# A change to a kernel

A Trainium2 kernel in Tile for eight cores. Each change is traced through the code before it is run; then its result is given, and at the end why.

## The inputs

From the reference program:

~~~python
D_MODEL = 2048
BATCH = 1
SEQ = 256
DEPTH = 1
SSM_WIDTH = D_MODEL // 2
SSM_GROUP = 16
SSM_GROUPS = SSM_WIDTH // SSM_GROUP
SSM_STATE = 64
DT_MIN = 0.001
DT_MAX = 0.1
ATTN_HEADS = 8
HEAD_DIM = 128
ATTN_WIDTH = ATTN_HEADS * HEAD_DIM
MOBA_BLOCK = 256
MOBA_TOPK = 3
Q_BLOCK = 128
REL_BUCKETS = 32
REL_MAX_DIST = 128
D_FF = 4 * D_MODEL
N_MOD = 6
EPS = 1e-6
NEG_INF = -1e30
IN_WIDTH = SSM_WIDTH + 3 * ATTN_WIDTH + 2 * D_MODEL
kernel_name = "hybrid_s5_moba_gated_block"
~~~

The reference program's inputs, by name, type and shape, before any split over the cores:

~~~text
x: bfloat16 [1, 256, 2048]
c: bfloat16 [1, 2048]
rel_bias: bfloat16 [32, 8]
w_ada: bfloat16 [1, 2048, 12288]
b_ada: bfloat16 [1, 12288]
norm_mix_g: bfloat16 [1, 2048]
w_in: bfloat16 [1, 2048, 8192]
ssm_a_re: bfloat16 [1, 64, 64]
ssm_a_im: bfloat16 [1, 64, 64]
ssm_log_dt: bfloat16 [1, 64]
ssm_b_re: bfloat16 [1, 64, 64, 16]
ssm_b_im: bfloat16 [1, 64, 64, 16]
ssm_c_re: bfloat16 [1, 64, 16, 64]
ssm_c_im: bfloat16 [1, 64, 16, 64]
ssm_d: bfloat16 [1, 1024]
w_glu: bfloat16 [1, 1024, 1024]
b_glu: bfloat16 [1, 1024]
w_proj_ssm: bfloat16 [1, 1024, 2048]
w_proj_attn: bfloat16 [1, 1024, 2048]
w_out: bfloat16 [1, 2048, 2048]
norm_mlp_g: bfloat16 [1, 2048]
w_ff1: bfloat16 [1, 2048, 8192]
w_ff2: bfloat16 [1, 8192, 2048]
norm_final_g: bfloat16 [2048]
~~~

## The kernel

This version passes the check below.

~~~python
import math
import numpy as np
import concourse.bass as bass
import concourse.tile as tile
from concourse.replica_groups import get_cc_xor_peer_info
from concourse import mybir
BF = mybir.dt.bfloat16
F16 = mybir.dt.float16
F32 = mybir.dt.float32
AF = mybir.ActivationFunctionType
OP = mybir.AluOpType
AX = mybir.AxisListType
GROUPS = [list(range(8))]
ALL = ("core_a", "core_b", "hbm")
EPS = 1e-6
MAGIC = 12582912.0
NB = 383
def input_shard_spec():
    return {
        "norm_mix_g": (None, ALL),
        "norm_mlp_g": (None, ALL),
        "ssm_a_re": (None, ALL, None),
        "ssm_a_im": (None, ALL, None),
        "ssm_log_dt": (None, ALL),
        "ssm_b_re": (None, ALL, None, None),
        "ssm_b_im": (None, ALL, None, None),
        "ssm_c_re": (None, ALL, None, None),
        "ssm_c_im": (None, ALL, None, None),
        "ssm_d": (None, ALL),
        "w_glu": (None, None, ALL),
        "b_glu": (None, ALL),
        "w_proj_ssm": (None, None, ALL),
        "w_proj_attn": (None, None, ALL),
        "w_out": (None, None, ALL),
        "w_ff1": (None, None, ALL),
        "w_ff2": (None, ALL, None),
    }
def _consts():
    import ml_dtypes
    parts = {}
    cols = []
    pos = 0
    def put(name, arr):
        nonlocal pos
        full = np.zeros((128, arr.shape[1]), np.float32)
        full[: arr.shape[0]] = arr
        parts[name] = (pos, arr.shape[1])
        cols.append(full)
        pos += arr.shape[1]
    p = np.arange(128)
    put("maskc", (p[:, None] // 16 == np.arange(8)[None, :]).astype(np.float32))
    ms = np.zeros((128, 4, 8), np.float32)
    for s in range(4):
        for i in range(128):
            ms[i, s, 2 * s + i // 64] = 1.0
    put("masks", ms.reshape(128, 32))
    put("mtok", (p[:, None] % 32 == p[None, :] % 32).astype(np.float32))
    rel = np.arange(256)
    nf = np.maximum(rel, 1).astype(np.float32)
    large = 16 + (np.log(nf / np.float32(16)) / np.float32(math.log(8)) * np.float32(16)).astype(np.int32)
    bucket = np.where(rel < 16, rel, np.minimum(large, 31))
    e = np.zeros((33, NB), np.float32)
    for n in range(NB):
        if n <= 255:
            e[bucket[255 - n], n] = 1.0
        else:
            e[32, n] = -1e30
    put("onehot", e)
    return np.concatenate(cols, axis=1).astype(ml_dtypes.bfloat16), parts
def kernel(tc: tile.TileContext, ins: dict, outs: list) -> None:
    from contextlib import ExitStack
    nc = tc.nc
    V, S, G, PE = nc.vector, nc.scalar, nc.gpsimd, nc.tensor
    carr, cpos = _consts()
    csplit = cpos["mtok"][0]
    cdram = nc.inline_tensor(carr, name="kconsts")
    wdram = nc.dram_tensor("bias_rows", [1, 384], BF)
    with ExitStack() as st:
        P = st.enter_context(tc.sbuf_pool(name="keep", bufs=1))
        PS = st.enter_context(tc.psum_pool(name="ps", bufs=1))
        def T(shape, dt=BF, name=None, **kw):
            return P.tile(shape, dt, name=name, **kw)
        def mmt(shape, dt=F32, name="mm"):
            return PS.tile(shape, dt, name=name, tag="mm", bufs=5)
        def tpt(shape, dt=BF, name="tp"):
            return PS.tile(shape, dt, name=name, tag="tp", bufs=2)
        misc = PS.tile([128, 512], F32, name="misc")
        modps = misc[:, 0:24].rearrange("p (m e) -> p m e", e=2)
        aall = T([128, 8, 4], F32, "aall")
        yall = T([128, 8, 256], BF, "yall")
        attall = T([128, 8, 256], BF, "attall")
        ysall = T([128, 8, 256], BF, "ysall")
        mall = T([128, 2, 8, 256], BF, "mall")
        x1all = T([128, 2, 8, 257], BF, "x1all")
        sxall = T([128, 8, 4], F32, "sxall")
        xrall = T([128, 8, 64], BF, "xrall")
        g2all = T([128, 8, 2], F32, "g2all")
        yv = yall[:].rearrange("p r f -> p (r f)").rearrange("p (h r f) -> p h r f", h=2, r=8)
        attv = attall[:].rearrange("p r f -> p (r f)").rearrange("p (h r f) -> p h r f", h=2, r=8)
        peer = T([128, 3, 256], F16, "peer")
        sall = T([128, 8, 2], BF, "sall")
        finall = x1all[:].rearrange("p h r f -> p (h r f)")[:, 0 : 8 * 512].rearrange("p (r f) -> p r f", r=8)
        dsts = {
            "a": aall[:],
            "y": yall[:],
            "att": attall[:],
            "ys": ysall[:],
            "m0": mall[:, 0],
            "m1": mall[:, 1],
            "x0": x1all[:, 0, :, 0:256],
            "x1": x1all[:, 1, :, 0:256],
            "s": sxall[:],
            "xr": xrall[:],
            "g2": g2all[:],
            "r0": yv[:, 0],
            "r1": yv[:, 1],
            "r2": attv[:, 0],
            "r3": attv[:, 1],
            "f0": finall[:, :, 0:256],
            "f2": finall[:, :, 256:384],
            "f3": finall[:, :, 384:512],
            "fs": sall[:],
            "q": peer[:, 0],
            "k": peer[:, 1],
            "v": peer[:, 2],
        }
        names = list(dsts)
        cc = st.enter_context(
            tc.collective(replica_groups=GROUPS, shared_outs=[dsts[n] for n in names[:11] + ["fs", "q", "k", "v"]], sems=len(names))
        )
        st.enter_context(tc.manual_schedule())
        def xchg(n, src, pat, key, wait=True):
            dst, sem = dsts[n], cc.sems[names.index(n)]
            inc = cc.remote_dma_broadcast_einops(dst, src, remote_sem=sem, **{key: pat})
            waits = [(sem, inc, dst)]
            if wait:
                receive(waits)
            return waits
        def receive(waits):
            for sem, inc, dst in waits:
                cc.wait_inc(sem, inc, acquire=[dst])
        def gather(n, src, wait=True):
            return xchg(n, src, "R p f -> S p R f", "repeat", wait)
        def scatter(n, src):
            xchg(n, src, "R p S f -> S p R f", "rearrange")
        def swap(n, halves):
            dst, sem = dsts[n], cc.sems[names.index(n)]
            for arm in tc.SwitchCoreId([mybir.EngineType.Pool], n=128):
                to = get_cc_xor_peer_info(arm.logical, 1)
                cc.remote_dma(
                    dst,
                    halves[1 - arm.logical % 2],
                    remote_sem=sem,
                    pid=to.peer_pid,
                    routing_id=to.peer_routing_id,
                    dma_engine_mask=to.peer_dma_mask,
                )
            cc.wait_inc(sem, 16, acquire=[dst])
        issued = []
        depth = [5]
        fences = T([1, 16], F32, "fences")
        held = []
        def fence():
            fence.n = getattr(fence, "n", -1) + 1
            return G.memset(fences[0:1, fence.n : fence.n + 1], 0.0)
        def hold(inst):
            held.append(inst)
        def load(out, in_, free=False):
            d = nc.sync.dma_start(out=out, in_=in_)
            while held:
                tc.add_manual_dep(
                    d.ins,
                    held.pop().ins.name,
                    mybir.DependencyInfo(mybir.DependencyClass.Sync, mybir.DependencyReason.DATA),
                    reason="after the exchange",
                )
            if not free and len(issued) >= depth[0]:
                tc.add_manual_dep(
                    d.ins,
                    issued[-depth[0]].ins.name,
                    mybir.DependencyInfo(mybir.DependencyClass.Sync, mybir.DependencyReason.DATA),
                    reason="stream order",
                )
            issued.append(d)
            return d
        def load_k(t, src, nk, step=4, **kw):
            for k in range(0, nk, step):
                load(t[:, k : k + step], src[:, k : k + step], **kw)
        win_src = ins["w_in"][0].rearrange("(k p) n -> p k n", p=128)
        f1src = ins["w_ff1"][0].rearrange("(k p) n -> p k n", p=128)
        f2src = ins["w_ff2"][0].rearrange("(k p) (j h c) -> p k j h c", p=128, j=4, h=2)
        ada, wp, wg, wpj, wf1, wf2 = {}, {}, {}, {}, {}, {}
        def load_ada(m, lo=0, hi=16, **kw):
            if m not in ada:
                ada[m] = P.tile([128, 16, 256], BF, name=f"ada{m}", tag="R8", bufs=4)
            src = wada_src[:, :, bass.ds(pid * 256 + m * 2048, 256)]
            for k in range(lo, hi, 4):
                load(ada[m][:, k : k + 4], src[:, k : k + 4], **kw)
        def own_k(k):
            return bass.ds(hb * 8 + k, 4) if k < 8 else bass.ds(16 - hb * 8 + (k - 8) - 8, 4)
        def load_wp(s):
            if s == 0:
                wp[s] = P.tile([128, 16, 128], BF, name=f"wp{s}", tag="W4", bufs=4)
                for k in range(0, 16, 4):
                    load(wp[s][:, k : k + 4], win_src[:, own_k(k), bass.ds(pid * 128, 128)])
            else:
                wp[s] = P.tile([128, 8, 256], BF, name=f"wp{s}", tag="W4", bufs=4)
                for k in range(0, 8, 4):
                    load(wp[s][:, k : k + 4], win_src[:, own_k(k), bass.ds((pid >> 1) * 256 + s * 1024, 256)])
        def load_wg(s):
            wg[s] = T([128, 16, 256], BF, f"wg{s}", tag=("A8", "E8")[s])
            for k in range(0, 16, 4):
                load(wg[s][:, k : k + 4], win_src[:, own_k(k), bass.ds(pid * 256 + 4096 + s * 2048, 256)])
        def load_pj(name, src):
            wpj[name] = P.tile([128, 8, 256], BF, name=name, tag="W4", bufs=4)
            load_k(wpj[name], src.rearrange("(k p) n -> p k n", p=128), 8)
        def load_wf1(h):
            if h < 2:
                t = T([128, 16, 256], BF, f"wf1_{h}", tag=("X8", "A8")[h])
                wf1[h] = t[:]
            else:
                if h == 2:
                    load.pair = T([128, 2, 16, 256], BF, "wf1_23", tag="C16")
                wf1[h] = load.pair[:, h - 2]
            load_k(wf1[h], f1src[:, :, h * 256 : (h + 1) * 256], 16)
        def load_wf2(h, j):
            if j % 2 == 0:
                t = P.tile([128, 2, 8, 256], BF, name=f"wf2_{h}_{j}", tag="R8", bufs=4)
                wf2[h, j], wf2[h, j + 1] = t[:, 0], t[:, 1]
            load_k(wf2[h, j], f2src[:, :, j, h], 8)
        sp = nc.sync
        rowsc = T([16, 128], BF, "rowsc")
        S.dma_start(out=rowsc[:], in_=ins["c"][0].rearrange("(k p) -> k p", p=128))
        identt, anti, timet = (T([128, n], BF, nm) for n, nm in ((128, "identt"), (128, "anti"), (256, "time")))
        ones128 = T([128, 128], BF, "ones128")
        G.memset(ones128[:], 1.0)
        G.affine_select(identt[:], ones128[:], [[-1, 128]], OP.is_equal, 0.0, base=0, channel_multiplier=1)
        ident = identt[:]
        xin = T([128, 2, 2048], BF, "xin", tag="A8")
        def load_x(q, b, **kw):
            load(
                xin[:, b, q * 1024 : (q + 1) * 1024],
                ins["x"][0, b * 128 : (b + 1) * 128, q * 1024 : (q + 1) * 1024],
                **kw,
            )
        for q in range(2):
            for b in range(2):
                load_x(q, b, free=True)
        rowsB = T([8, 128], BF, "rowsB")
        rowsD = T([4, 128], BF, "rowsD")
        ldt = T([4, 2], BF, "ldt")
        cnat = T([128, 2, 64], BF, "cnat")
        bnat = T([128, 2, 4, 16], BF, "bnat")
        rowsA = T([14, 128], BF, "rowsA")
        G.dma_start(out=ldt[:], in_=ins["ssm_log_dt"][0].rearrange("(s l) -> s l", l=2))
        G.dma_start(out=rowsB[0:4, :], in_=ins["ssm_a_re"][0].rearrange("(s l) n -> s (l n)", l=2))
        G.dma_start(out=rowsB[4:8, :], in_=ins["ssm_a_im"][0].rearrange("(s l) n -> s (l n)", l=2))
        cb = T([128, carr.shape[1]], BF, "cb")
        G.dma_start(out=cb[:, 0:csplit], in_=cdram[:, 0:csplit])
        S.dma_start(out=rowsA[12:14, :], in_=ins["norm_mix_g"][0].rearrange("(j p) -> j p", p=128))
        half = T([128, 2], F32, "half")
        V.memset(half[:], -0.5)
        actw = T([128, 1], F32, "actw")
        S.activation(actw[:], half[:, 0:1], AF.Exp)
        G.affine_select(anti[:], ones128[:], [[1, 128]], OP.is_equal, 0.0, base=-127, channel_multiplier=1)
        G.iota(timet[:], [[1, 256]], base=0, channel_multiplier=0, allow_small_or_imprecise_dtypes=True)
        pid = nc.partition_id()
        hb = pid & 1
        wada_src = ins["w_ada"][0].rearrange("(k p) n -> p k n", p=128)
        load_ada(1, free=True)
        bada = ins["b_ada"][0].rearrange("(m f) -> m f", f=2048)
        for j in range(2):
            S.dma_start(out=rowsA[6 * j : 6 * j + 6, :], in_=bada[:, bass.ds(pid * 256 + j * 128, 128)])
        tbl = T([33, 1], BF, "tbl")
        V.memset(tbl[:], 1.0)
        sp.dma_start(out=tbl[0:32, :], in_=ins["rel_bias"][:, bass.ds(pid, 1)])
        sp.dma_start(out=rowsD[0:2, :], in_=ins["norm_mlp_g"][0].rearrange("(j p) -> j p", p=128))
        sp.dma_start(out=rowsD[2:3, :], in_=ins["b_glu"][:, :])
        sp.dma_start(out=rowsD[3:4, :], in_=ins["ssm_d"][:, :])
        load_ada(0)
        for i, n in enumerate(("ssm_b_re", "ssm_b_im")):
            G.dma_start(out=bnat[:, i], in_=ins[n][0].rearrange("(s l) n p -> (l n) s p", l=2))
        for i, n in enumerate(("ssm_c_re", "ssm_c_im")):
            G.dma_start(out=cnat[:, i], in_=ins[n][0].rearrange("g p n -> (g p) n"))
        load_wp(0)
        o33 = cpos["onehot"][0]
        load(cb[0:33, o33:], cdram[0:33, o33:], free=True)
        load_wp(1)
        depth[0] = 4
        load_wp(2)
        load_wp(3)
        load_wg(0)
        load_wg(1)
        wglu = T([128, 8, 128], BF, "wglu")
        load(wglu[:], ins["w_glu"][0].rearrange("(k p) n -> p k n", p=128))
        def C(name, nr=128):
            o, w = cpos[name]
            return cb[0:nr, o : o + w]
        onesf = T([128, 128], F32, "onesf")
        V.memset(onesf[:], 1.0)
        onesb = T([128, 1], BF, "onesb")
        V.memset(onesb[:], 1.0)
        hpi = T([128, 1], F32, "hpi")
        V.memset(hpi[:], math.pi / 2)
        wbs = T([1, 384], BF, "wbs")
        V.memset(wbs[:], 0.0)
        hh = T([128, 2, 16, 256], F16, "hh", tag="C16")
        hT, xn = hh[:, 0], hh[:, 1].rearrange("p k c -> p (k c)").rearrange("p (b f) -> p b f", b=2)
        identh = T([128, 128], F16, "identh")
        V.tensor_copy(identh[:], ident)
        warmt = T([128, 256], BF, "warmt")
        V.memset(warmt[:], 0.0)
        identf = T([128, 128], F32, "identf")
        V.tensor_copy(identf[:], ident)
        def warm(n):
            w = mmt([128, 256], F32, "warm")
            for _ in range(n):
                PE.matmul(w[:], warmt[:, 0:128], warmt[:], start=True, stop=True)
            return w
        pt = tpt([128, 16], BF, "cT")
        PE.transpose(pt[:], rowsc[:], ident[0:16, 0:16])
        colsC = T([128, 16], F32, "colsC")
        V.tensor_copy(colsC[:], pt[:])
        th = T([128, 16], F32, "csig")
        S.activation(th[:], colsC[:], AF.Tanh, scale=0.5)
        V.tensor_scalar(th[:], th[:], 0.5, 0.5, OP.mult, OP.add)
        cact = T([128, 16, 2], BF, "cact")
        V.tensor_tensor(th[:], th[:], colsC[:], OP.mult)
        V.tensor_copy(cact[:, :, 0], th[:])
        V.tensor_tensor(cact[:, :, 1], th[:], cact[:, :, 0], OP.subtract)
        junk = T([128, 512], BF, "junk")
        sqj = T([128, 1024], BF, "sqj", tag="K2")
        sqv = T([128, 1024], BF, "sqv", tag="L2")
        ssx = T([128, 2, 2], F32, "ssx")
        def square_x(q, b):
            src = xin[:, b, q * 1024 : (q + 1) * 1024]
            acc = ssx[:, b, q : q + 1]
            if b:
                V.scalar_tensor_tensor(sqv[:], src, 1.0, src, OP.mult, OP.mult, accum_out=acc)
            else:
                S.activation(sqj[:], src, AF.Square, accum_out=acc)
        square_x(0, 0)
        square_x(0, 1)
        dtr = T([4, 2, 64], F32, "dtr")
        S.activation(dtr[:], ldt[:].unsqueeze(2).broadcast_to([4, 2, 64]), AF.Exp)
        ptb = tpt([128, 8], BF, "rowsBT")
        PE.transpose(ptb[:], rowsB[:], ident[0:8, 0:8])
        dps = misc[:, 32:36]
        PE.transpose(dps, dtr[:].rearrange("s l n -> s (l n)"), identf[0:4, 0:4])
        colsB = T([128, 8], F32, "colsB")
        V.tensor_copy(colsB[:], ptb[:])
        areT, aimT = colsB[:, 0:4], colsB[:, 4:8]
        dtT = T([128, 4], F32, "dtT")
        V.tensor_copy(dtT[:], dps)
        mag = T([128, 4], F32, "mag")
        fr = T([128, 4], F32, "fr")
        tmp4 = T([128, 4], F32, "tmp4")
        V.tensor_tensor(mag[:], dtT[:], areT, OP.mult)
        V.tensor_tensor(fr[:], dtT[:], aimT, OP.mult)
        V.tensor_scalar(fr[:], fr[:], 1.0 / (2 * math.pi), None, OP.mult)
        V.tensor_scalar(tmp4[:], fr[:], MAGIC, MAGIC, OP.add, OP.subtract)
        V.tensor_tensor(fr[:], fr[:], tmp4[:], OP.subtract)
        square_x(1, 0)
        S.activation(mag[:], mag[:], AF.Exp)
        abs4 = T([128, 4], F32, "abs4")
        V.scalar_tensor_tensor(abs4[:], fr[:], -1.0, fr[:], OP.mult, OP.max)
        def rsq(ap):
            w = ap.shape[1]
            G.tensor_scalar(ap, ap, 2048 * EPS, None, OP.add)
            G.tensor_tensor(ap, ap, half[:, 0:w], OP.pow)
        rsx = T([128, 2], F32, "rsx")
        def normalise():
            V.tensor_tensor(rsx[:], ssx[:, :, 0], ssx[:, :, 1], OP.add)
            rsq(rsx[:])
        def scale_x(q, b):
            c = slice(q * 1024, (q + 1) * 1024)
            V.tensor_scalar(xn[:, b, c], xin[:, b, bass.ds((1024 - hb * 1024) if q else hb * 1024, 1024)], rsx[:, b : b + 1], math.sqrt(2048), OP.mult, OP.mult)
        def x_transpose(g, tile):
            for i in range(4):
                for b in range(2):
                    k = g * 4 + i
                    PE.transpose(tile[:, i, b * 128 : (b + 1) * 128], xn[:, b, k * 128 : (k + 1) * 128], identh[:])
            xtp.append(tile)
        def hi_part(k, eng):
            src = xT[:, k] if k < 8 else xtp[k // 4][:, k % 4]
            ak = aown[:, k // 2, k % 2 : k % 2 + 1]
            bk = aown[:, k // 2, 2 + k % 2 : 3 + k % 2]
            if eng is S:
                S.activation(hT[:, k], src, AF.Identity, bias=bk, scale=ak)
            else:
                eng.tensor_scalar(hT[:, k], src, ak, bk, OP.mult, OP.add)
        xtp = []
        modc = T([128, 6, 2], F32, "modc")
        def mod(m):
            for j in range(2):
                for k in range(16):
                    PE.matmul(
                        modps[:, 2 * m + j],
                        ada[m][:, k, j * 128 : (j + 1) * 128],
                        cact[:, k],
                        start=(k == 0),
                        stop=(k == 15),
                    )
        def mod_out(m):
            V.tensor_tensor(modc[:, m], modps[:, 2 * m : 2 * m + 2, 0], badaT[:, m], OP.add)
            V.tensor_tensor(modc[:, m], modps[:, 2 * m : 2 * m + 2, 1], modc[:, m], OP.add)
        square_x(1, 1)
        normalise()
        ab = T([128, 2, 4], F32, "ab")
        S.activation(ab[:, 1], fr[:], AF.Sin, scale=6.283185)
        S.activation(ab[:, 0], abs4[:], AF.Sin, scale=-6.283185, bias=hpi[:])
        ph = T([128, 4, 256], F32, "ph", tag="G4")
        for s in range(4):
            S.mul(ph[:, s], timet[:], fr[:, s : s + 1])
        pta = tpt([128, 14], BF, "rowsAT")
        PE.transpose(pta[:], rowsA[:], ident[0:14, 0:14])
        colsA = T([128, 14], F32, "colsA")
        V.tensor_copy(colsA[:], pta[:])
        badaT = colsA[:, 0:12].rearrange("p (j m) -> p m j", j=2)
        gmixT = T([128, 2], F32, "gmixT")
        V.tensor_copy(gmixT[:], colsA[:, 12:14])
        for q in range(2):
            for b in range(2):
                scale_x(q, b)
        rd = T([128, 4, 256], F32, "rd", tag="H4")
        V.tensor_scalar(rd[:], ph[:], MAGIC, MAGIC, OP.add, OP.subtract)
        V.tensor_tensor(rd[:], ph[:], rd[:], OP.subtract)
        asend = T([128, 4], F32, "asend")
        mod(1)
        mod_out(1)
        V.scalar_tensor_tensor(asend[:, 0:2], modc[:, 1], 1.0, gmixT[:], OP.add, OP.mult)
        bpad = T([128, 2, 4, 8, 16], BF, "bpad", tag="L2")
        G.memset(bpad[:], 0.0)
        abar = T([128, 2, 4], F32, "abar")
        V.tensor_tensor(abar[:], ab[:], mag[:].unsqueeze(1).broadcast_to([128, 2, 4]), OP.mult)
        den = T([128, 4], F32, "den")
        tmp5 = T([128, 4], F32, "tmp5")
        pre = T([128, 4], F32, "pre")
        fre = T([128, 4], F32, "fre")
        fim = T([128, 4], F32, "fim")
        V.tensor_tensor(den[:], areT, areT, OP.mult)
        V.tensor_tensor(tmp4[:], aimT, aimT, OP.mult)
        V.tensor_scalar(pre[:], abar[:, 0], 1.0, None, OP.subtract)
        V.tensor_tensor(fim[:], abar[:, 1], areT, OP.mult)
        V.tensor_tensor(den[:], den[:], tmp4[:], OP.add)
        V.tensor_tensor(fre[:], pre[:], areT, OP.mult)
        V.tensor_tensor(tmp5[:], pre[:], aimT, OP.mult)
        V.reciprocal(den[:], den[:])
        V.tensor_tensor(tmp4[:], abar[:, 1], aimT, OP.mult)
        V.tensor_tensor(fim[:], fim[:], tmp5[:], OP.subtract)
        V.tensor_tensor(fre[:], fre[:], tmp4[:], OP.add)
        V.tensor_tensor(fim[:], fim[:], den[:], OP.mult)
        V.tensor_tensor(fre[:], fre[:], den[:], OP.mult)
        wt = warm(8)
        def keep_warm(n):
            for _ in range(n):
                PE.matmul(wt[:], warmt[:, 0:128], warmt[:], start=True, stop=True)
        xT = T([128, 8, 256], F16, "xT", tag="X8")
        for g in range(2):
            tile_ = tpt([128, 4, 256], F16, "xTp")
            x_transpose(g, tile_)
            S.copy(xT[:, 4 * g : 4 * g + 4], tile_[:])
        x_transpose(2, mmt([128, 4, 256], F16, "xTp"))
        cp = T([128, 4, 256], F32, "cp", tag="I4")
        S.activation(cp[:], rd[:], AF.Abs)
        sins = T([128, 4, 2, 256], BF, "sins")
        cosT = T([128, 4, 256], BF, "cosT")
        BT = T([128, 2, 4, 128], BF, "BT")
        S.activation(sins[:, :, 0], rd[:], AF.Sin, scale=6.283185)
        keep_warm(3)
        mod(0)
        mod_out(0)
        V.tensor_copy(asend[:, 2:4], modc[:, 0])
        gather("a", asend[:])
        x_transpose(3, mmt([128, 4, 256], F16, "xTp"))
        bb = T([128, 2, 4, 16], F32, "bb")
        bt = T([128, 2, 4, 16], F32, "bt")
        fre_b = fre[:].unsqueeze(2).broadcast_to([128, 4, 16])
        fim_b = fim[:].unsqueeze(2).broadcast_to([128, 4, 16])
        V.tensor_tensor(bb[:, 0], bnat[:, 0], fre_b, OP.mult)
        V.tensor_tensor(bt[:, 0], bnat[:, 1], fim_b, OP.mult)
        V.tensor_tensor(bb[:, 1], bnat[:, 1], fre_b, OP.mult)
        V.tensor_tensor(bt[:, 1], bnat[:, 0], fim_b, OP.mult)
        for half_ in range(2):
            ps_ = slice(half_ * 64, half_ * 64 + 64)
            for i in range(2):
                V.tensor_tensor(
                    bpad[ps_, i].rearrange("p s g c -> p (s g) c")[:, half_ : half_ + 31 : 10],
                    bb[ps_, i],
                    bt[ps_, i],
                    (OP.subtract, OP.add)[i],
                )
        keep_warm(9)
        tb_ = mmt([128, 8, 128], BF, "tB")
        for i in range(2):
            for s in range(4):
                PE.transpose(tb_[:, i * 4 + s], bpad[:, i, s].rearrange("p g c -> p (g c)"), ident)
        aown = T([128, 8, 4], F32, "aown")
        V.tensor_copy(aown[:, 0:4], aall[:, bass.ds(hb * 4, 4)])
        V.tensor_copy(aown[:, 4:8], aall[:, bass.ds(4 - hb * 4, 4)])
        korder = (8, 0, 1, 6, 2, 9, 3, 4, 5, 10, 12, 7, 11, 13, 14, 15)
        for k in korder:
            hi_part(k, S if 8 <= k < 12 else G if 6 <= k < 8 else V)
        S.copy(BT[:].rearrange("p i s c -> p (i s) c"), tb_[:])
        S.activation(cosT[:], cp[:], AF.Sin, scale=-6.283185, bias=hpi[:])
        V.tensor_scalar(sins[:, :, 1], sins[:, :, 0], -1.0, None, OP.mult)
        xown = T([128, 2, 256], BF, "xown")
        G.tensor_copy(xown[:], xin[:, :, bass.ds(pid * 256, 256)])
        cpad = T([128, 2, 8, 64], BF, "cpad", tag="K2")
        for i in range(2):
            G.tensor_tensor(
                cpad[:, i],
                cnat[:, i].unsqueeze(1).broadcast_to([128, 8, 64]),
                C("maskc").unsqueeze(2).broadcast_to([128, 8, 64]),
                OP.mult,
            )
        def proj(w, nm, cols=slice(0, 128), order=range(16)):
            ps = mmt([128, 256], F32, nm)
            for n, k in enumerate(order):
                PE.matmul(ps[:], w[:, k, cols], hT[:, k], start=(n == 0), stop=(n == 15))
            return ps
        uT = T([128, 256], BF, "uT")
        keep_warm(5)
        ups = proj(wp[0], "u", order=korder)
        V.tensor_copy(uT[:], ups[:])
        zz = T([128, 4, 2, 256], BF, "zz", tag="G4")
        bus, t1s = {}, {}
        def ssm_in(s):
            bu = mmt([128, 2, 256], F32, "bu")
            for i in range(2):
                PE.matmul(bu[:, i], BT[:, i, s], uT[:], start=True, stop=True)
            b = P.tile([128, 2, 256], BF, name="bus", bufs=4)
            if s < 2:
                V.tensor_copy(b[:], bu[:])
            else:
                S.copy(b[:], bu[:])
            bus[s] = b
        fronts, rots = {}, {}
        def rot_front(s, eng=None):
            eng = eng or V
            b = bus[s]
            t1 = P.tile([128, 2, 256], BF, name="t1", bufs=2)
            t2 = P.tile([128, 2, 256], BF, name="t2", bufs=2)
            V.tensor_tensor(t1[:], b[:], cosT[:, s].unsqueeze(1).broadcast_to([128, 2, 256]), OP.mult)
            eng.tensor_tensor(t2[:, 0], b[:, 1], sins[:, s, 0], OP.mult)
            eng.tensor_tensor(t2[:, 1], b[:, 0], sins[:, s, 1], OP.mult)
            fronts[s] = t1, t2
        def rot_add(s):
            t1, t2 = fronts[s]
            V.tensor_tensor(t1[:], t1[:], t2[:], OP.add)
        def rot_scan(s):
            for i in range(2):
                V.tensor_tensor_scan(
                    zz[:, s, i],
                    mag[:, s : s + 1].broadcast_to([128, 256]),
                    fronts[s][0][:, i],
                    0.0,
                    OP.mult,
                    OP.add,
                )
        def rot_back(s):
            p1 = P.tile([128, 2, 256], BF, name="p1", bufs=2)
            p2 = P.tile([128, 2, 256], BF, name="p2", bufs=2)
            V.tensor_tensor(p1[:], zz[:, s], cosT[:, s].unsqueeze(1).broadcast_to([128, 2, 256]), OP.mult)
            V.tensor_tensor(p2[:], zz[:, s], sins[:, s], OP.mult)
            rots[s] = p1, p2
        yps = None
        def rot_sum(s):
            p1, p2 = rots[s]
            r = P.tile([128, 2, 256], BF, name="rsm", bufs=2)
            for i in range(2):
                G.tensor_tensor(r[:, i], p1[:, i], p2[:, 1 - i], OP.add)
            rots[s] = (r, None)
        def ssm_out(s, pp):
            p1, p2 = pp
            ops_ = [(CR, p1[:, 0]), (CIn, p1[:, 1])]
            if p2 is not None:
                ops_ += [(CR, p2[:, 1]), (CIn, p2[:, 0])]
            for n, (l, r) in enumerate(ops_):
                PE.matmul(yps[:], l[:, s], r, start=(s == 0 and n == 0), stop=(s == 3 and n == 3))
        for s in range(4):
            ssm_in(s)
        PE.matmul(misc[0:1, 128 : 128 + NB], tbl[:, :], C("onehot", 33), start=True, stop=True)
        half_qkv = {}
        def proj_pair(s, nm, mul):
            ps = mmt([128, 2, 256], F32, nm)
            for e in range(2):
                for k in range(8):
                    PE.matmul(
                        ps[:, e], wp[s][:, k, e * 128 : (e + 1) * 128], hT[:, k], start=(k == 0), stop=(k == 7)
                    )
            t = T([128, 2, 256], F16, nm + "2")
            S.mul(t[:], ps[:], mul)
            half_qkv[nm] = t[:]
            swap(nm, [t[:, 0], t[:, 1]])
        def own_add(nm, out):
            t = half_qkv[nm].rearrange("p e t -> p (e t)")[:, bass.ds(hb * 256, 256)]
            G.tensor_tensor(out, t, dsts[nm], OP.add)
        qH = T([128, 256], F16, "qh")
        kH = T([128, 256], F16, "kh")
        vv = T([128, 2, 128], BF, "vv")
        S.copy(wbs[:, 0:NB], misc[0:1, 128 : 128 + NB])
        G.dma_start(out=wdram[:, :], in_=wbs[:])
        xoT = T([128, 2, 256], BF, "xoT")
        xop = mmt([128, 2, 256], BF, "xop")
        for j in range(2):
            for b in range(2):
                PE.transpose(xop[:, j, b * 128 : (b + 1) * 128], xown[:, b, j * 128 : (j + 1) * 128], ident)
        proj_pair(1, "q", 128 ** -0.5)
        tc_ = tpt([128, 8, 128], BF, "tC")
        for i in range(2):
            for s in range(4):
                PE.transpose(
                    tc_[:, i * 4 + s], cpad[:, i].rearrange("p g n -> p (g n)")[:, s * 128 : (s + 1) * 128], ident
                )
        CR = T([128, 4, 128], BF, "CR")
        CIn = T([128, 4, 128], BF, "CIn")
        S.copy(CR[:], tc_[:, 0:4])
        S.mul(CIn[:], tc_[:, 4:8], -1.0)
        S.copy(xoT[:], xop[:])
        ptd = tpt([128, 4], BF, "rowsDT")
        PE.transpose(ptd[:], rowsD[:], ident[0:4, 0:4])
        colsD = T([128, 4], F32, "colsD")
        S.copy(colsD[:], ptd[:])
        gmlpT, bgluT, dskT = colsD[:, 0:2], colsD[:, 2:3], colsD[:, 3:4]
        bgh = T([128, 1], F32, "bgh")
        S.mul(bgh[:], bgluT, 0.5)
        rot_front(0)
        rot_add(0)
        rot_front(1)
        rot_scan(0)
        rot_add(1)
        rot_back(0)
        rot_sum(0)
        proj_pair(2, "k", 1.0)
        own_add("q", qH[:])
        gb = T([128, 256], BF, "gb")
        G.dma_start(out=gb[:], in_=bass.AP(wdram, 0, [[1, 128], [1, 256]]))
        rot_front(2)
        rot_scan(1)
        rot_add(2)
        rot_back(1)
        rot_sum(1)
        vps = mmt([128, 2, 256], F32, "v")
        for b in range(2):
            for k in range(8):
                PE.matmul(
                    vps[:, b], hT[:, k, b * 128 : (b + 1) * 128], wp[3][:, k], start=(k == 0), stop=(k == 7)
                )
        v2 = T([128, 2, 2, 128], F16, "v2")
        for e in range(2):
            S.copy(v2[:, e], vps[:, :, e * 128 : (e + 1) * 128])
        half_qkv["v"] = v2[:].rearrange("p e b d -> p e (b d)")
        swap("v", [half_qkv["v"][:, e] for e in range(2)])
        own_add("k", kH[:])
        own_add("v", vv[:].rearrange("p b d -> p (b d)"))
        rot_front(3)
        rot_scan(2)
        rot_add(3)
        S.activation(actw[:], half[:, 0:1], AF.Exp)
        sig = T([128, 2, 2, 256], F32, "sig", tag="H4")
        gps = {}
        def gate_mm(s, j, ks=range(16)):
            if ks[0] == 0:
                gps[s, j] = mmt([128, 256], F32, "gate")
            for k in ks:
                PE.matmul(gps[s, j][:], wg[s][:, k, j * 128 : (j + 1) * 128], hT[:, k], start=(k == 0), stop=(k == 15))
        def gate_out(s, j):
            ps = gps[s, j]
            S.activation(sig[:, s, j], ps[:], AF.Tanh, scale=0.5)
        yps = mmt([128, 256], F32, "yps")
        ssm_out(0, rots[0])
        gate_mm(0, 0)
        gate_out(0, 0)
        rot_back(2)
        ssm_out(1, rots[1])
        ssm_out(2, rots[2])
        rot_scan(3)
        rot_back(3)
        sct = mmt([128, 2, 256], F32, "score")
        sps, pes = [sct[:, 0], sct[:, 1]], []
        for qb in range(2):
            nk = 128 * (qb + 1)
            sp = sps[qb]
            qs = slice(qb * 128, (qb + 1) * 128)
            PE.matmul(sp[:, 0:nk], anti[:], gb[:, 256 - nk : 256], start=True, stop=False)
            PE.matmul(sp[:, 0:nk], qH[:, qs], kH[:, 0:nk], start=False, stop=True)
        gate_mm(0, 1, range(10))
        ssm_out(3, rots[3])
        gate_mm(0, 1, range(10, 16))
        nms = []
        def score_max(qb):
            nk = 128 * (qb + 1)
            nm = P.tile([128, 1], F32, name="nm", bufs=2)
            V.reduce_max(nm[:], sps[qb][:, 0:nk], axis=AX.X)
            V.tensor_scalar(nm[:], nm[:], -1.0, None, OP.mult)
            nms.append(nm)
        score_max(0)
        score_max(1)
        for qb in range(2):
            nk = 128 * (qb + 1)
            sp = sps[qb]
            nm = nms[qb]
            pe = P.tile([128, 256], BF, name="pe", bufs=2)
            rsum = P.tile([128, 1], F32, name="rsum", bufs=2)
            S.activation(pe[:, 0:nk], sp[:, 0:nk], AF.Exp, bias=nm[:], accum_out=rsum[:])
            pes.append((pe, rsum))
        yf = T([128, 256], F32, "yf", tag="f1", bufs=2)
        V.scalar_tensor_tensor(yf[:], uT[:], dskT, yps[:], OP.mult, OP.add)
        gt = T([128, 256], F32, "gt", tag="f1", bufs=2)
        V.scalar_tensor_tensor(gt[:], yf[:], 0.044715 * 0.7978845608028654, yf[:], OP.mult, OP.mult)
        V.scalar_tensor_tensor(gt[:], gt[:], 0.7978845608028654, yf[:], OP.add, OP.mult)
        S.activation(gt[:], gt[:], AF.Tanh)
        def probs(qb):
            pe, rsum = pes[qb]
            V.reciprocal(rsum[:], rsum[:])
            V.tensor_scalar(pe[:, 0 : 128 * (qb + 1)], pe[:, 0 : 128 * (qb + 1)], rsum[:], None, OP.mult)
        probs(0)
        yg = T([128, 256], BF, "yg")
        V.scalar_tensor_tensor(yg[:], gt[:], 1.0, yf[:], OP.add, OP.mult)
        got_y = gather("y", yg[:], wait=False)
        fy = fence()
        load_pj("wpa", ins["w_proj_attn"][0])
        load_pj("wps", ins["w_proj_ssm"][0])
        load_ada(2)
        load_pj("wout0", ins["w_out"][0, 0:1024, :])
        w1src = ins["w_out"][0, 1024:2048, :].rearrange("(k p) n -> p k n", p=128)
        wpj["wout1"] = P.tile([128, 8, 256], BF, name="wout1", tag="W4", bufs=4)
        load(wpj["wout1"][:, 0:4], w1src[:, 0:4])
        load(wpj["wout1"][:, 4:8], w1src[:, 4:8])
        probs(1)
        pT = T([128, 3, 128], BF, "pT")
        gate_out(0, 1)
        gate_mm(1, 0)
        ptp = tpt([128, 3, 128], BF, "ptp")
        for qb in range(2):
            for kb in range(qb + 1):
                PE.transpose(ptp[:, qb + kb], pes[qb][0][:, kb * 128 : (kb + 1) * 128], ident)
        V.tensor_copy(pT[:], ptp[:])
        gate_mm(1, 1, range(4))
        gate_out(1, 0)
        ops = mmt([128, 256], F32, "oT")
        PE.matmul(ops[:, 0:128], vv[:, 0], pT[:, 0], start=True, stop=True)
        PE.matmul(ops[:, 128:256], vv[:, 0], pT[:, 1], start=True, stop=False)
        PE.matmul(ops[:, 128:256], vv[:, 1], pT[:, 2], start=False, stop=True)
        gate_mm(1, 1, range(4, 11))
        att = T([128, 256], BF, "att")
        V.tensor_scalar(att[:], ops[:], 4.0, None, OP.mult)
        got_att = gather("att", att[:], wait=False)
        fatt = fence()
        load_ada(4, 0, 4)
        hold(fy)
        load_ada(4, 4, 8)
        hold(fatt)
        load_ada(4, 8, 12)
        receive(got_y)
        zg = mmt([128, 256], F32, "zg")
        for k in range(8):
            PE.matmul(zg[:], wglu[:, k], yall[:, k], start=(k == 0), stop=(k == 7))
        sg = T([128, 256], F32, "sg", tag="f1", bufs=2)
        S.activation(sg[:], zg[:], AF.Tanh, bias=bgh[:], scale=0.25)
        gate_mm(1, 1, range(11, 16))
        ys = T([128, 256], BF, "ys")
        V.scalar_tensor_tensor(ys[:], sg[:], 1.0, yg[:], OP.add, OP.mult)
        got_ys = gather("ys", ys[:], wait=False)
        fys = fence()
        receive(got_att)
        receive(got_ys)
        hold(fys)
        load_ada(4, 12)
        load_ada(3, 0, 8)
        gate_out(1, 1)
        mb = T([128, 2, 256], F32, "mb", tag="K2")
        ma = T([128, 2, 256], F32, "ma", tag="L2")
        mg = T([128, 2, 256], BF, "mg")
        def merge(which, j):
            w, src = (("wps", ysall), ("wpa", attall))[which]
            pm = mmt([128, 256], F32, "pm")
            for k in range(8):
                PE.matmul(pm[:], wpj[w][:, k, j * 128 : (j + 1) * 128], src[:, k], start=(k == 0), stop=(k == 7))
            V.scalar_tensor_tensor((ma, mb)[which][:, j], sig[:, which, j], 1.0, pm[:], OP.add, OP.mult)
        merge(1, 0)
        merge(1, 1)
        for j in range(2):
            merge(0, j)
            V.tensor_tensor(mg[:, j], ma[:, j], mb[:, j], OP.add)
            gather(f"m{j}", mg[:, j])
        fm = fence()
        hold(fm)
        load_ada(3, 8)
        load_wf1(0)
        x1 = T([128, 2, 256], F32, "x1", tag="I4")
        xr = T([128, 8, 2, 32], BF, "xr")
        sq = T([128, 2, 256], BF, "sq")
        pay = T([128, 2, 256], BF, "pay")
        spay = T([128, 4], F32, "spay")
        pos = []
        def out_proj(j, h):
            for r in range(8):
                k = 2 * r + h
                PE.matmul(
                    pos[j][:],
                    wpj[f"wout{k // 8}"][:, k % 8, j * 128 : (j + 1) * 128],
                    mall[:, h, r],
                    start=(h == 0 and r == 0),
                    stop=(h == 1 and r == 7),
                )
        mod(2)
        mod_out(2)
        warm(4)
        g1q = T([128, 2], F32, "g1q")
        V.tensor_scalar(g1q[:], modc[:, 2], 0.125, None, OP.mult)
        mod(4)
        ssp = misc[:, 32:34]
        def residual(j):
            V.scalar_tensor_tensor(x1[:, j], pos[j][:], g1q[:, j : j + 1], xoT[:, j], OP.mult, OP.add)
            S.activation(sq[:, j], x1[:, j], AF.Square)
            V.tensor_scalar(pay[:, j], x1[:, j], a2[:, j : j + 1], None, OP.mult)
            gather(f"x{j}", pay[:, j])
        mod_out(4)
        a2 = T([128, 2], F32, "a2")
        V.scalar_tensor_tensor(a2[:], modc[:, 4], 1.0, gmlpT, OP.add, OP.mult)
        for j in range(2):
            pos.append(mmt([128, 256], F32, "po"))
            out_proj(j, 0)
        out_proj(0, 1)
        residual(0)
        out_proj(1, 1)
        mod(3)
        warm(4)
        residual(1)
        mod_out(3)
        V.tensor_copy(spay[:, 0:2], modc[:, 3])
        for b in range(2):
            for j in range(2):
                PE.matmul(ssp[:, b : b + 1], sq[:, j, b * 128 : (b + 1) * 128], onesb[:], start=(j == 0), stop=(j == 1))
        V.tensor_copy(spay[:, 2:4], ssp)
        gather("s", spay[:])
        fx = fence()
        warm(15)
        hold(fx)
        load_wf1(1)
        load_wf1(2)
        load_wf1(3)
        load_ada(5)
        for h in range(2):
            for j in range(4):
                load_wf2(h, j)
        load(cb[:, csplit:o33], cdram[:, csplit:o33])
        gfin = T([128, 512], BF, "gfin")
        for j in range(4):
            load(
                gfin[j * 32 : (j + 1) * 32, :],
                ins["norm_final_g"][j * 512 : (j + 1) * 512].unsqueeze(0).broadcast_to([32, 512]),
            )
        ssr = T([128, 2, 2], F32, "ssr")
        xrg = T([128, 4, 4, 32], BF, "xrg")
        fT = T([128, 8, 256], BF, "fT")
        def ff1(zp, m, hs):
            for h in hs:
                for r in range(8):
                    k = 2 * r + h
                    PE.matmul(
                        zp[:],
                        wf1[m // 2][:, k, (m % 2) * 128 : (m % 2) * 128 + 128],
                        x1all[:, h, r, 0:257],
                        start=(h == 0 and r == 0),
                        stop=(h == 1 and r == 7),
                    )
        def ff1_out(m, zp):
            fz = P.tile([128, 256], F32, name="fz", tag="gzt", bufs=2)
            c2 = P.tile([128, 1], F32, name="c2", bufs=2)
            V.tensor_copy(c2[:], zp[:, 256:257])
            V.tensor_tensor(fz[:], zp[:, 0:256], rbc[:], OP.mult)
            V.tensor_scalar(fz[:], fz[:], c2[:], 0.0, OP.add, OP.max)
            S.activation(fT[:, m], fz[:], AF.Square)
        zps = [mmt([128, 257], F32, "zf") for _ in range(2)]
        for h in range(2):
            for m in range(2):
                for r in range(8):
                    PE.matmul(
                        zps[m][:, 0:256],
                        wf1[0][:, 2 * r + h, m * 128 : m * 128 + 128],
                        x1all[:, h, r, 0:256],
                        start=(h == 0 and r == 0),
                        stop=(h == 1 and r == 7),
                    )
        for h in range(2):
            V.tensor_copy(x1all[:, h, :, 256], sxall[:, :, h])
        V.reduce_sum(ssr[:, 0], sxall[:, :, 2:4].rearrange("p r b -> p b r"), axis=AX.X)
        rsq(ssr[:, 0])
        dgt = T([128, 2, 128], F32, "dgt")
        for b in range(2):
            V.tensor_scalar(dgt[:, b], identf[:], ssr[:, 0, b : b + 1], math.sqrt(2048), OP.mult, OP.mult)
        for m in range(2):
            for k in range(16):
                PE.matmul(
                    zps[m][:, 256:257],
                    wf1[0][:, k, m * 128 : m * 128 + 128],
                    x1all[:, k % 2, k // 2, 256:257],
                    start=(k == 0),
                    stop=(k == 15),
                )
        PE.matmul(misc[:, 128:384], onesf[:], dgt[:].rearrange("p b t -> p (b t)"), start=True, stop=True)
        rbc = T([128, 256], F32, "rbc")
        S.copy(rbc[:], misc[:, 128:384])
        ff1_out(0, zps[0])
        ff1_out(1, zps[1])
        for m in (2, 4):
            zps = [mmt([128, 257], F32, "zf") for _ in range(2)]
            for c in range(4):
                for e in range(2):
                    for k in range(4 * c, 4 * c + 4):
                        PE.matmul(
                            zps[e][:],
                            wf1[m // 2][:, k, e * 128 : e * 128 + 128],
                            x1all[:, k % 2, k // 2],
                            start=(k == 0),
                            stop=(k == 15),
                        )
            for e in range(2):
                ff1_out(m + e, zps[e])
        for j in range(2):
            S.copy(xr[:, :, j, :], x1[:, j].rearrange("p (s t) -> p s t", s=8))
        scatter("xr", xr[:].rearrange("p s j t -> p s (j t)"))
        for m in range(6, 8):
            zp = mmt([128, 257], F32, "zf")
            ff1(zp, m, (0, 1))
            ff1_out(m, zp)
            if m == 6:
                mod(5)
                mod_out(5)
                gather("g2", modc[:, 5])
        xv = xrall[:].rearrange("p (j o) (i t) -> p o i j t", o=2, i=2)
        for g in range(4):
            G.tensor_copy(xrg[:, g], xv[:, g // 2, g % 2])
        epst = T([128, 1], F32, "epst")
        V.memset(epst[:], 2048 * EPS)
        S.activation(actw[:], onesf[:, 0:1], AF.Sqrt)
        gfs = T([128, 512], F32, "gfs")
        G.tensor_scalar(gfs[:], gfin[:], math.sqrt(2048), None, OP.mult)
        sendt = T([128, 4, 8, 4, 32], BF, "sendt", tag="E8")
        tiles = [(0, j, gl) for j in range(4) for gl in range(2)] + [(1, j, gl) for gl in range(2) for j in range(4)]
        def ff2_mm(ps, h, j, gl, ks):
            for k in ks:
                PE.matmul(
                    ps[:],
                    wf2[h, j][:, k, gl * 128 : gl * 128 + 128],
                    fT[:, k],
                    start=(k == 0),
                    stop=(k == 7),
                )
        def ff2_out(n, ps, h, j, gl):
            m = j * 4 + 2 * h + gl
            dst = sendt[:, 2 * h + gl, :, j, :]
            s2 = g2all[:, m // 2, m % 2 : m % 2 + 1]
            srcv = ps[:].rearrange("p (s t) -> p s t", s=8)
            if n % 2:
                S.mul(dst, srcv, s2)
            else:
                V.tensor_scalar(dst, srcv, s2, None, OP.mult)
        first = []
        for n in range(3):
            ps = mmt([128, 256], F32, "f2")
            ff2_mm(ps, *tiles[n], range(7))
            first.append(ps)
        for n in range(3):
            ff2_mm(first[n], *tiles[n], range(7, 8))
            ff2_out(n, first[n], *tiles[n])
        for n in range(3, 16):
            ps = mmt([128, 256], F32, "f2")
            ff2_mm(ps, *tiles[n], range(8))
            ff2_out(n, ps, *tiles[n])
            if n == 7:
                for g in range(2):
                    scatter(f"r{g}", sendt[:, g].rearrange("p s j t -> p s (j t)"))
            elif n == 11 or n == 15:
                scatter(f"r{n // 4}", sendt[:, n // 4].rearrange("p s j t -> p s (j t)"))
        fo = T([128, 514], BF, "fo")
        ssf = T([128, 4], F32, "ssf")
        rv = [yv[:, 0], yv[:, 1], attv[:, 0], attv[:, 1]]
        for g in range(4):
            fp = mmt([128, 128], F32, "fp")
            PE.matmul(fp[:], xrg[:, g].rearrange("p j t -> p (j t)"), ident, start=True, stop=False)
            for r in range(8):
                PE.matmul(fp[:], rv[g][:, r], ident, start=False, stop=(r == 7))
            cs = slice(g * 128, (g + 1) * 128)
            V.tensor_tensor(fo[:, cs], fp[:], gfs[:, cs], OP.mult)
            S.activation(junk[:, 0:128], fp[:], AF.Square, accum_out=ssf[:, g : g + 1])
            if g == 1:
                late = gather("f0", fo[:, 0:256], wait=False)
            elif g == 2:
                late += gather("f2", fo[:, 256:384], wait=False)
                V.tensor_tensor(ssf[:, 0:1], ssf[:, 0:1], ssf[:, 1:2], OP.add)
                V.tensor_tensor(ssf[:, 0:1], ssf[:, 0:1], ssf[:, 2:3], OP.add)
            elif g == 3:
                V.tensor_tensor(ssf[:, 0:1], ssf[:, 0:1], ssf[:, 3:4], OP.add)
                V.tensor_copy(fo[:, 512:513], ssf[:, 0:1])
                V.tensor_tensor(fo[:, 513:514], ssf[:, 0:1], fo[:, 512:513], OP.subtract)
                late += gather("fs", fo[:, 512:514], wait=False)
                late += gather("f3", fo[:, 384:512], wait=False)
        receive(late[2:3])
        ssq = misc[:, 40:56].rearrange("p (r l) -> p r l", l=2)
        PE.matmul(ssq, C("mtok"), sall[:], start=True, stop=True)
        rsf = T([128, 8], F32, "rsf")
        V.reduce_sum(rsf[:], ssq, axis=AX.X)
        S.activation(rsf[:], rsf[:], AF.Sqrt, bias=epst[:])
        V.reciprocal(rsf[:], rsf[:])
        receive(late[0:2] + late[3:])
        ov = outs[0][0].rearrange("(r t) (j c) -> j t r c", t=32, j=4)
        for q in range(2):
            for r in range(4 * q, 4 * q + 4):
                if r % 4 == 3:
                    S.mul(finall[:, r, 0:512], finall[:, r, 0:512], rsf[:, r : r + 1])
                else:
                    V.tensor_scalar(finall[:, r, 0:512], finall[:, r, 0:512], rsf[:, r : r + 1], None, OP.mult)
            rs = slice(4 * q, 4 * q + 4)
            for j in range(4):
                nc.sync.dma_start(out=ov[j][:, rs], in_=finall[j * 32 : (j + 1) * 32, rs, 0:512])
~~~

## The check

Each version is built for the chip and then run in the instruction-level simulator with its race detector on. The run must end, and the outputs must be finite and agree with the reference within bounds. A version can fail by a data race, a semaphore race, a deadlock, NaN or inf, wrong values, a read of memory that it has not written, or a refusal by the build. The simulator fills memory that was never written with NaN and refuses most reads of bytes that still belong to an earlier tile. Tile gives a tile its slot at its first write; tiles of one tag take their slots in the order in which the code first writes them, while other ready work may be reordered; a deadlock over slots is found when the kernel is built.

## Change 1, to the kernel above

~~~diff
--- before.py
+++ after.py
@@ -156,9 +156,32 @@
                     dma_engine_mask=to.peer_dma_mask,
                 )
             cc.wait_inc(sem, 16, acquire=[dst])
+        fences = T([1, 16], F32, "fences")
+        def to_first(n, src):
+            for arm in tc.SwitchCoreId([mybir.EngineType.Pool], n=128):
+                r = arm.logical % 8
+                if r == 0:
+                    G.memset(fences[0:1, 15:16], 0.0)
+                    continue
+                to = get_cc_xor_peer_info(arm.logical, r)
+                cc.remote_dma(
+                    dsts[n][:, r],
+                    src,
+                    remote_sem=cc.sems[names.index(n)],
+                    pid=to.peer_pid,
+                    routing_id=to.peer_routing_id,
+                    dma_engine_mask=to.peer_dma_mask,
+                )
+        def at_first(ns):
+            for arm in tc.SwitchCoreId([mybir.EngineType.Pool], n=128):
+                if arm.logical % 8:
+                    G.memset(fences[0:1, 15:16], 0.0)
+                    continue
+                inc = sum(bin(get_cc_xor_peer_info(arm.logical + r, r).peer_dma_mask).count("1") for r in range(1, 8))
+                for n in ns:
+                    cc.wait_inc(cc.sems[names.index(n)], inc, acquire=[dsts[n][:, 1:8]])
         issued = []
         depth = [5]
-        fences = T([1, 16], F32, "fences")
         held = []
         def fence():
             fence.n = getattr(fence, "n", -1) + 1
@@ -988,32 +1011,33 @@
             V.tensor_tensor(fo[:, cs], fp[:], gfs[:, cs], OP.mult)
             S.activation(junk[:, 0:128], fp[:], AF.Square, accum_out=ssf[:, g : g + 1])
             if g == 1:
-                late = gather("f0", fo[:, 0:256], wait=False)
+                to_first("f0", fo[:, 0:256])
             elif g == 2:
-                late += gather("f2", fo[:, 256:384], wait=False)
+                to_first("f2", fo[:, 256:384])
                 V.tensor_tensor(ssf[:, 0:1], ssf[:, 0:1], ssf[:, 1:2], OP.add)
                 V.tensor_tensor(ssf[:, 0:1], ssf[:, 0:1], ssf[:, 2:3], OP.add)
             elif g == 3:
                 V.tensor_tensor(ssf[:, 0:1], ssf[:, 0:1], ssf[:, 3:4], OP.add)
                 V.tensor_copy(fo[:, 512:513], ssf[:, 0:1])
                 V.tensor_tensor(fo[:, 513:514], ssf[:, 0:1], fo[:, 512:513], OP.subtract)
-                late += gather("fs", fo[:, 512:514], wait=False)
-                late += gather("f3", fo[:, 384:512], wait=False)
-        receive(late[2:3])
+                to_first("f3", fo[:, 384:512])
+                to_first("fs", fo[:, 512:514])
+                V.tensor_copy(sall[:, 0], fo[:, 512:514])
+        at_first(["f0", "f2", "f3", "fs"])
         ssq = misc[:, 40:56].rearrange("p (r l) -> p r l", l=2)
         PE.matmul(ssq, C("mtok"), sall[:], start=True, stop=True)
         rsf = T([128, 8], F32, "rsf")
         V.reduce_sum(rsf[:], ssq, axis=AX.X)
         S.activation(rsf[:], rsf[:], AF.Sqrt, bias=epst[:])
         V.reciprocal(rsf[:], rsf[:])
-        receive(late[0:2] + late[3:])
         ov = outs[0][0].rearrange("(r t) (j c) -> j t r c", t=32, j=4)
         for q in range(2):
             for r in range(4 * q, 4 * q + 4):
+                piece = finall[:, r, 0:512] if r else fo[:, 0:512]
                 if r % 4 == 3:
-                    S.mul(finall[:, r, 0:512], finall[:, r, 0:512], rsf[:, r : r + 1])
+                    S.mul(finall[:, r, 0:512], piece, rsf[:, r : r + 1])
                 else:
-                    V.tensor_scalar(finall[:, r, 0:512], finall[:, r, 0:512], rsf[:, r : r + 1], None, OP.mult)
+                    V.tensor_scalar(finall[:, r, 0:512], piece, rsf[:, r : r + 1], None, OP.mult)
             rs = slice(4 * q, 4 * q + 4)
             for j in range(4):
                 nc.sync.dma_start(out=ov[j][:, rs], in_=finall[j * 32 : (j + 1) * 32, rs, 0:512])
~~~

### Trace

1. The diff, hunk by hunk.
- Hunk 1 moves `fences = T([1, 16], F32, "fences")` earlier. It adds `to_first` (one `remote_dma` from each core with index 1 to 7 into slot r of core 0) and `at_first` (waits on core 0 only). Both use Pool, column 15 of `fences`, and `cc.sems` of the named keys.
- Hunk 2 replaces the four final gathers f0, f2, fs, f3 by `to_first`. It adds `V.tensor_copy(sall[:, 0], fo[:, 512:514])`, and replaces both `receive` calls by `at_first`. The final scaling takes slot 0 from `fo` instead of `finall[:, 0]`.

2. Does `fences` clash anywhere? `fence()` is called for fy, fatt, fys, fm and fx, which is n = 0 to 4. Column 15 is inside 16 columns, and the tile keeps its name and shape. A memset into SBUF is legal on Pool. Closed by the five calls.

3. Which core does each send reach? For logical 1, r = 1 and 1 xor 1 = 0. For logical 5, r = 5 and 5 xor 5 = 0. For logical 7, r = 7 and 7 xor 7 = 0. The destinations are `dsts[n][:, r]`. For f0 that is `finall[:, r, 0:256]`, [128, 256], against `fo[:, 0:256]`. For f2 and f3 both sides have 128 columns. For fs it is `sall[:, r]`, [128, 2], against `fo[:, 512:514]`. Shapes agree, and core 0 sends nothing.

4. What does core 0 wait for? `inc` sums the set bits of the mask of the peer info of core r with xor r, for r = 1 to 7, which is the same call each sender makes when `arm.logical` is r. In `swap` the wait is a constant 16 for one transfer. Whether every mask has a popcount matching the increment is decided inside `remote_dma`, which is not printed, so this stays undetermined. Each of the four semaphores gets one round of seven senders and is waited for at its whole total. No partial total is used, so no wait can be met by the wrong subset.

5. Can a sender overwrite core 0's `x1all` while ff1 still reads it? `finall` is a view of the first 4096 elements of `x1all`. A sender reaches g = 1 only after its waits for r0 to r3, which include core 0's scatters. Those carry `sendt` data that core 0 computed from `fT`, the output of its ff1 matmuls. Core 0's reads of `x1all` therefore precede the arrivals. Closed by the scatters before the `fo` loop.

6. Is the local use of slot 0 sound? `fo[:, 0:512]` is written by the four `V.tensor_tensor` over `fp`, and `sall[:, 0]` by the new copy of `fo[:, 512:514]`, both [128, 2] bf16. Slot 0 is outside `dsts[n][:, 1:8]`, so no remote write touches it. The loop reads `piece = fo[:, 0:512]` at r = 0 and writes `finall[:, 0, 0:512]`. Sources and destinations are SBUF, legal for V and S. The sends only read `fo`, and nothing writes those columns afterwards.

7. Are the writes ordered before the reads on core 0? `wait_inc` acquires slots 1 to 7 of f0, f2, f3 and fs, and the matmul on `sall` and the scaling follow in program order. How an acquire inside a `SwitchCoreId` arm becomes waits on PE, V and S is not shown. On the printed lines the acquire names the right bytes.

8. What happens on cores 1 to 7? In `at_first`, `if arm.logical % 8:` leads to one memset and `continue`, so these cores wait for nothing. The code after it is common to all cores:
`PE.matmul(ssq, C("mtok"), sall[:], start=True, stop=True)`.
Who wrote `sall` there? The tile is made by `sall = T([128, 8, 2], BF, "sall")` under its own name in a pool with bufs=1. No memset touches it. Its only earlier writer was the `gather("fs", ...)` that filled all eight slots on every core; that gather is removed.

9. By hand for core 3. `sall[:, 0]` gets the local copy, 2 columns. `sall[:, 1]` to `sall[:, 7]`, 14 columns on 128 partitions, are written by nobody: remote sends go to core 0 only, including core 3's own. The matmul operand is all 16 columns. Fourteen of them are bytes never written since the kernel began, which the simulator holds as NaN. The same is true on core 1 and core 7. On core 0 all seven slots arrive, so it is free of this.

10. Following the bytes further on core 3. A matmul column with NaN input gives NaN in `ssq[:, r, :]` for r = 1 to 7. `reduce_sum`, `Sqrt` and `reciprocal` keep it, so `rsf[:, 1:8]` is NaN. The scaling multiplies `finall[:, 1]` to `finall[:, 7]` by it, and the four `nc.sync.dma_start` into `outs[0]` run on every core. Even without the NaN, `finall[:, r]` there holds finite `x1all` data, not the final pieces. Slot 0 would be core 3's own piece, put where core 0's belongs.

11. Could only core 0's output matter? The names `to_first` and `at_first` suggest that intent, and which cores' outputs are compared is not printed. The read in step 8 still happens on seven cores, whichever output is compared, and the check lists a read of unwritten memory as a failure in itself.

12. Remaining places. Pool order: `at_first` is issued after all four sends on Pool, and core 0 has no send to delay its wait. Cores 1 to 7 wait for nothing from core 0 there, so no cycle forms. PSUM: `ssq` stays in `misc[:, 40:56]`, unchanged. Each added memset rewrites the same scratch element on Pool, which nobody reads.

13. Weighing. Core 0's path looks consistent, with the popcount total and the arm acquire as its only open points. On cores 1 to 7 the `ssq` matmul takes fourteen never-written columns of `sall`, on every schedule. This comes ahead of the NaN results and of the wrong finite data in `finall`. The forecast is a failure by a read of memory never written, with NaN on the way as the neighbouring description. A pass stays possible if only the first core is watched.

Verdict before the run: it reads memory that it has not written, or goes out of bounds (chance of passing: 27 in 100).

### Result

The version read memory that it had not written, or went out of bounds.

~~~text
concourse.bass_interp.WorkerFailure: Worker process crashed during simulation: 2 (exit code 1), 3 (exit code 1), 4 (exit code 1), 5 (exit code 1), 6 (exit code 1), 7 (exit code 1), 8 (exit code 1)
Worker 2 raised RuntimeError: Attempt to read data for sbuf tensor sall_111 (id: 16) accessed memory that's partially uninitialized
(The other workers' errors are in this exception's `raised`, and on stderr.)
~~~

## Trying a fix

Steps 8 and 9 found this fault. `sall_111` is the `sall` tile that the `ssq` matmul reads whole, and the seven workers 2 to 8 are likely cores 1 to 7. Slots 1 to 7 need defined bytes there, written where core 0's arrivals cannot meet them.

~~~diff
--- before.py
+++ after.py
@@ -176,5 +176,5 @@
             for arm in tc.SwitchCoreId([mybir.EngineType.Pool], n=128):
                 if arm.logical % 8:
-                    G.memset(fences[0:1, 15:16], 0.0)
+                    G.memset(sall[:, 1:8], 0.0)
                     continue
                 inc = sum(bin(get_cc_xor_peer_info(arm.logical + r, r).peer_dma_mask).count("1") for r in range(1, 8))
~~~

Cores 1 to 7 now zero exactly the fourteen unwritten columns before the matmul; core 0 never takes that arm, so its arrivals meet no local write. `rsf` stays finite through `epst`, and `finall` there holds written data. The open risks are the popcount total, Tile's treatment of a `sall` write beside another arm's acquire, and a comparison of every core's output, which would find wrong values outside core 0. The first core alone being compared seems somewhat likelier. Chance of passing: 66 in 100.

The patched version passed the check.

The pass confirms that the unwritten columns were the only thing the check refused, and that Tile accepts a `sall` write in one arm beside the acquire in another. It does not show right outputs on cores 1 to 7: the patch quiets the check there, and the eight output DMAs, four for each `q`, still send stale `finall` slots. Nothing of the change is given up. The patched version was not run on a chip.

## Why change 1 failed

The rule comes from the message: a matmul's read of partially uninitialized SBUF stops that core's worker, whether or not its result is used. Before the change, `gather("fs", ...)` protected the `ssq` matmul by filling all eight slots on every core.

No wait could replace it: `cc.wait_inc` declares a count for later accesses of the acquired bytes, and nothing arrives on the other cores.

On a chip, likely only the checker objects: leftover bytes on seven cores never reach the first core's result. Not run.

The trace in hindsight. The forecast was right. Steps 8 and 9 decided it.

Step 5 is false in "only after its waits for r0 to r3": `fo[:, 0:256]` needs r0 and r1 only. Its conclusion holds, since core 0's r0 scatter already needs all eight `fT` slices.

Step 13 is false in "A pass stays possible if only the first core is watched": the read stops workers 2 to 8 whichever output is compared, as step 11 had said.

Step 10 is false in "the four `nc.sync.dma_start`": the inner loop over `j` runs for both values of `q`, so each core starts eight. Its conclusion, that every core writes its output, holds.

Step 12 is false in treating core 0's wait as an instruction in the Pool order: `cc.wait_inc` executes nothing here and holds no engine, and later accesses of the acquired bytes wait. Its conclusion, that no cycle forms, holds.

Steps 4 and 7 rested on left-out lines, the popcount total and an acquire inside an arm. The failing result settles neither; the patched version, which keeps both, passes the simulator. Step 11 left open which outputs are compared; that pass, with stale data still sent out on seven cores, suggests that only the first core's output is.

To carry over. When an exchange that filled a buffer on every core is narrowed to fewer receivers, list each later read of that buffer that still runs on a core left out, and find who writes the bytes that it reads there.
